# A change to a kernel

A Trainium2 kernel in Tile. Each change is traced through the code before it is run; then its result is given, and at the end why.

## The inputs

From the reference program:

~~~python
D_MODEL = 2048
BATCH = 1
SEQ = 256
DEPTH = 1
RWKV_WIDTH = 1024
RWKV_HEAD_DIM = 64
RWKV_HEADS = RWKV_WIDTH // RWKV_HEAD_DIM
DECAY_LORA = 64
ICLR_LORA = 64
GN_EPS = 64e-5
MOBA_WIDTH = 1024
MOBA_HEAD_DIM = 64
MOBA_HEADS = MOBA_WIDTH // MOBA_HEAD_DIM
MOBA_BLOCK = 256
MOBA_TOPK = 3
QUERY_CHUNK = 16
RMS_EPS = 1e-6
NEG_INF = -1e30
IN_SPLITS = (RWKV_WIDTH, RWKV_WIDTH, RWKV_WIDTH, RWKV_WIDTH, DECAY_LORA, ICLR_LORA,
             MOBA_WIDTH, MOBA_WIDTH, MOBA_WIDTH, MOBA_WIDTH, D_MODEL, D_MODEL)
IN_COLS = 4 * RWKV_WIDTH + DECAY_LORA + ICLR_LORA + 4 * MOBA_WIDTH + 2 * D_MODEL
kernel_name = "hybrid_rwkv7_moba_gated_block"
_first_inputs = setup_inputs
_narrow_inputs = setup_inputs
~~~

The reference program's inputs, by name, type and shape:

~~~text
x: float32 [1, 256, 2048]
norm_w: float32 [1, 2048]
w_in: float32 [1, 2048, 12416]
mu_r: float32 [1, 1024]
mu_k: float32 [1, 1024]
mu_v: float32 [1, 1024]
mu_w: float32 [1, 64]
mu_a: float32 [1, 64]
w0: float32 [1, 1024]
w_decay_up: float32 [1, 64, 1024]
a0: float32 [1, 1024]
w_iclr_up: float32 [1, 64, 1024]
k_k: float32 [1, 1024]
k_a: float32 [1, 1024]
r_k: float32 [1, 1024]
gn_w: float32 [1, 1024]
gn_b: float32 [1, 1024]
q_norm_w: float32 [1, 64]
k_norm_w: float32 [1, 64]
w_proj_rwkv: float32 [1, 1024, 2048]
w_proj_moba: float32 [1, 1024, 2048]
w_out: float32 [1, 2048, 2048]
~~~

## The kernel

This version passes the check below.

~~~python
import math
from contextlib import ExitStack
import concourse.bass as bass
import concourse.tile as tile
from concourse import mybir
from concourse.masks import make_identity
from concourse._compat import with_exitstack
F32 = mybir.dt.float32
F32R = mybir.dt.float32r
BF16 = mybir.dt.bfloat16
U8 = mybir.dt.uint8
AF = mybir.ActivationFunctionType
ALU = mybir.AluOpType
AX = mybir.AxisListType
P = 128
D = 2048
S = 256
KT = D // P
IN_COLS = 12416
GN_EPS = 64e-5
RMS_EPS = 1e-6
LAM = math.exp(-0.5)
C_R, C_K, C_V, C_ZA, C_WD = 0, 1024, 2048, 3072, 4096
C_Q, C_KQ, C_VQ, C_ZB = 4224, 5248, 6272, 7296
C_GA, C_GB = 8320, 10368
PV_NORM, PV_MUR, PV_MUK, PV_MUV, PV_W0, PV_A0 = 0, 16, 24, 32, 40, 48
PV_KK, PV_KA, PV_RK, PV_GW, PV_GB = 56, 64, 72, 80, 88
PV_MUWA, PV_QN, PV_KN, PV_N = 96, 97, 98, 99
@with_exitstack
def tile_hybrid_block(ctx: ExitStack, tc: tile.TileContext, x, pv, wdu, wau,
                      w_in, w_pr, w_pm, w_out, out):
    nc = tc.nc
    act, dve, pool, pe, sp = nc.scalar, nc.vector, nc.gpsimd, nc.tensor, nc.sync
    cp = ctx.enter_context(tc.tile_pool(name="cp", bufs=1))
    wp = ctx.enter_context(tc.tile_pool(name="wp", bufs=2))
    sb = ctx.enter_context(tc.tile_pool(name="sb", bufs=1))
    dp = ctx.enter_context(tc.tile_pool(name="dp", bufs=1, space=bass.MemoryType.DRAM))
    pm = ctx.enter_context(tc.tile_pool(name="pm", bufs=4, space=bass.MemoryType.PSUM))
    psd = ctx.enter_context(tc.tile_pool(name="psd", bufs=4, space=bass.MemoryType.PSUM))
    cnt = [0]
    def nm(s):
        cnt[0] += 1
        return f"{s}_{cnt[0]}"
    def T(tag, shape, dt=F32, bufs=1):
        return sb.tile(shape, dt, tag=tag, name=nm(tag), bufs=bufs)
    def PSM():
        return pm.tile([P, 512], F32, tag="pm", name=nm("pm"))
    def PSS():
        return psd.tile([P, 512], F32, tag="ps", name=nm("ps"))
    def C(name, shape, dt=F32):
        return cp.tile(shape, dt, tag=name, name=name)
    def f32(ap):
        return ap.bitcast(F32)
    xs = [[T(t, [P, 1024]) for t in row] for row in (("k", "cs"), ("a", "kk"))]
    def load_x(c0, c1):
        for t in range(2):
            sp.dma_start(xs[t][c0 // 1024][:, c0 % 1024:(c1 - 1) % 1024 + 1],
                         x[t * P:(t + 1) * P, c0:c1])
    load_x(0, 512)
    epsr = C("epsr", [P, 1])
    pool.memset(epsr, RMS_EPS)
    ident = C("ident", [P, P])
    make_identity(nc, ident)
    PV = C("pv", [P, PV_N])
    pool.dma_start(PV, pv)
    warm = C("warm", [P, 1])
    act.activation(warm, epsr, AF.Sqrt)
    epsg = C("epsg", [P, 1])
    pool.memset(epsg, GN_EPS)
    m2 = C("m2", [P, 2, 64], U8)
    mq = C("mq", [P, 2, P], U8)
    mtmp = T("LL1", [P, 3, P])
    mone = T("sg", [P, P])
    pool.memset(mone, 1.0)
    for i, (step, op) in enumerate(((1, ALU.is_gt), (1, ALU.is_ge), (-1, ALU.is_ge))):
        pool.affine_select(mtmp[:, i, :], mone, pattern=[[step, P]], compare_op=op, fill=0.0, base=0,
                           channel_multiplier=-step)
    for i in range(2):
        for p in range(2):
            sl = slice(64 * p, 64 * p + 64)
            dve.tensor_copy(m2[sl, i, :], mtmp[sl, i, sl])
    dve.tensor_copy(mq[:, 1, :], mtmp[:, 2, :])
    dve.tensor_copy(mq[:, 0, :], mone)
    bones = C("bones", [P, P], F32R)
    pool.memset(mone, 0.0)
    pool.memset(mone[0:64, 0:64], 1.0)
    pool.memset(mone[64:128, 64:128], 1.0)
    dve.tensor_copy(bones, mone)
    sel2 = C("sel2", [P, 2])
    pool.memset(sel2, 0.0)
    pool.memset(sel2[0:64, 0:1], 1.0)
    pool.memset(sel2[64:128, 1:2], 1.0)
    rst = C("rst", [P, 16, 65], BF16)
    pool.memset(rst, 1.0)
    pool.memset(rst[:, :, 0:1], 0.0)
    omu = C("omu", [P, 25])
    dve.tensor_scalar(omu[:, 0:24], PV[:, PV_MUR:PV_MUR + 24], -1.0, 1.0, ALU.mult, ALU.add)
    dve.tensor_scalar(omu[:, 24:25], PV[:, PV_MUWA:PV_MUWA + 1], -1.0, 1.0, ALU.mult, ALU.add)
    LL = [T(f"LL{p}", [P, 4, 4, 2, 64]) for p in range(2)]
    X64 = T("X64", [P, 16, 64])
    for ap in (LL[0], LL[1], X64):
        pool.memset(ap, 0.0)
    xh = C("xh", [P, KT, S], F32R)
    xl = C("xl", [P, KT, S], F32R)
    ssx = C("ssx", [P, 2, 2])
    rsx = C("rsx", [P, 2])
    rbc = C("rbc", [P, S])
    turned = {}
    def turn_x(*js):
        for j in js:
            turned[j] = pt = PSS()
            for t in range(2):
                for i in range(2):
                    k = 2 * j + i
                    pe.transpose(pt[:, i * S + t * P:i * S + (t + 1) * P],
                                 xs[t][k // 8][:, (k % 8) * P:(k % 8 + 1) * P], ident)
    def scale_hi(j, i):
        k = 2 * j + i
        act.activation(xh[:, k, :], turned[j][:, i * S:(i + 1) * S], AF.Identity,
                       scale=PV[:, PV_NORM + k:PV_NORM + k + 1])
    def scale_lo(j, i):
        k = 2 * j + i
        dve.scalar_tensor_tensor(xl[:, k, :], turned[j][:, i * S:(i + 1) * S],
                                 PV[:, PV_NORM + k:PV_NORM + k + 1], f32(xh[:, k, :]),
                                 ALU.mult, ALU.subtract)
    sqd = T("ep", [P, 1024])
    def square_x(t, hf):
        act.activation(sqd, xs[t][hf], AF.Square, accum_out=ssx[:, t, hf:hf + 1])
    def rms_x():
        dve.tensor_reduce(rsx, ssx, AX.X, ALU.add)
        act.activation(rsx, rsx, AF.Sqrt, bias=epsr, scale=1.0 / D)
        dve.reciprocal(rsx, rsx)
        pt = PSS()
        for t in range(2):
            pe.transpose(pt[:, t * P:(t + 1) * P], rsx[:, t:t + 1].to_broadcast([P, P]), ident)
        dve.tensor_copy(rbc, pt[:, 0:S])
    rbc2 = rbc.rearrange("p (o t) -> p o t", o=1).to_broadcast([P, 2, S])
    def normed(o, ps):
        dve.tensor_tensor(o.rearrange("p (f t) -> p f t", f=2), ps.rearrange("p (f t) -> p f t", f=2),
                          rbc2, ALU.mult)
    queue = []
    urgent = []
    done = set()
    def add_side(gen, mark=None):
        queue.append((gen, mark))
    def step(q):
        while q:
            gen, mark = q[0]
            try:
                next(gen)
                return
            except StopIteration:
                q.pop(0)
                if mark:
                    done.add(mark)
    def step_urgent():
        for gen in list(urgent):
            try:
                next(gen)
            except StopIteration:
                urgent.remove(gen)
    def pump():
        step_urgent()
        step(queue)
    def drain(mark=None):
        while (queue or urgent) and (mark is None or mark not in done):
            step_urgent()
            step(queue)
    jobs = []
    def split_hi(job, i=None):
        if not i:
            job["hi"] = wp.tile([P, 1024], F32R, tag="hi", name=nm("hi"), bufs=3)
            job["src"] = job["raw"][:, job["hf"] * 1024:(job["hf"] + 1) * 1024]
        c = slice(0, 1024) if i is None else slice(512 * i, 512 * i + 512)
        act.activation(job["hi"][:, c], job["src"][:, c], AF.Copy)
    def split_lo(job, i=None):
        if not i:
            job["lo"] = wp.tile([P, 1024], F32R, tag="lo", name=nm("lo"), bufs=3)
        c = slice(0, 1024) if i is None else slice(512 * i, 512 * i + 512)
        dve.tensor_tensor(job["lo"][:, c], job["src"][:, c], f32(job["hi"][:, c]), ALU.subtract)
    loads = []
    def emit_load(j):
        wsrc, r0, nk, c0, w = loads[j]["spec"]
        raw = wp.tile([P, 2048], F32, tag="raw", name=nm("raw"), bufs=2)
        loads[j]["raw"] = raw
        rv = raw.rearrange("p (k c) -> p k c", k=nk)
        cuts = (0, 1, 2, 4) if j == 0 else (0, 2, 4) if j < 3 else (0, nk)
        for ka, kb in zip(cuts, cuts[1:]):
            if j == 2 and ka:
                load_x(1536, 2048)
            sp.dma_start(rv[:, ka:kb, :],
                         wsrc[r0 + ka * P:r0 + kb * P, c0:c0 + w].rearrange("(k p) c -> p k c", p=P))
        if j < 2:
            load_x(*((512, 1024), (1024, 1536))[j])
    def chunk(wsrc, c0, w, kts, mm, post, pre=None, acc=None):
        nk = 2048 // w
        st = {}
        for b in range(kts // nk):
            ld = dict(spec=(wsrc, b * nk * P, nk, c0, w))
            loads.append(ld)
            for hf in range(2):
                jobs.append(dict(ld=len(loads) - 1, hf=hf, st=st, mm=mm, k0=b * nk + hf * nk // 2,
                                 nk=nk // 2, w=w, last=kts - 1, first=(b == 0 and hf == 0),
                                 end=(b == kts // nk - 1 and hf == 1), post=post, pre=pre))
    ordered = {mybir.EngineType.DVE, mybir.EngineType.Activation, mybir.EngineType.PE}
    def run_jobs(look):
        n = len(jobs)
        emitted = [0]
        def ensure(j):
            while emitted[0] <= j and emitted[0] < len(loads):
                emit_load(emitted[0])
                emitted[0] += 1
        def prep(i):
            jb = jobs[i]
            ensure(jb["ld"] + 1)
            jb["raw"] = loads[jb["ld"]]["raw"]
            if i >= KT // 2:
                split_hi(jb)
                split_lo(jb)
            elif i:
                split_hi(jb)
                scale_hi(i, 0)
                scale_hi(i, 1)
                split_lo(jb)
                scale_lo(i, 0)
                scale_lo(i, 1)
            else:
                for u in range(2):
                    split_hi(jb, u)
                    scale_hi(0, u)
                    split_lo(jb, u)
                    scale_lo(0, u)
        def run(i):
            jb = jobs[i]
            if jb["first"] and jb["pre"]:
                jb["pre"]()
            jb["mm"](jb)
            if jb["end"]:
                jb["post"](jb["st"])
            pump()
        wt = PSS()
        with tc.manual_schedule(engines=ordered):
            for _ in range(8):
                pe.transpose(wt[:, 0:P], ident, ident)
            for j, i, turns, sqs in ((None, 0, (0, 1), ()), (None, 1, (), ()), (0, 2, (2, 3), ()),
                                     (1, 3, (), ((0, 0), (1, 0))), (2, 4, (4, 5), ((0, 1), (1, 1))),
                                     (3, 5, (6, 7), ())):
                if j is not None:
                    run(j)
                turn_x(*turns)
                prep(i)
                for a in sqs:
                    square_x(*a)
        for i in range(6, n + look):
            if i < n:
                prep(i)
            if i == 6:
                rms_x()
            if i >= look:
                run(i - look)
    def mm_fm(mh, ml):
        def f(jb):
            st, w, nk = jb["st"], jb["w"], jb["nk"]
            nf = w // P
            if jb["first"]:
                st["ps"] = [PSM() for _ in range((nf + 1) // 2)]
            hi = jb["hi"].rearrange("p (k c) -> p k c", k=nk)
            lo = jb["lo"].rearrange("p (k c) -> p k c", k=nk)
            order = [(i, fi, (ps,)) for i, ps in ((0, 0), (0, 2), (0, 1), (1, 0), (1, 2), (1, 1)) for fi in range(nf)] if (
                jb is jobs[0]) else [(i, fi, (0, 1, 2)) for i in range(nk) for fi in range(nf)]
            for i, fi, passes in order:
                k = jb["k0"] + i
                o = st["ps"][fi // 2][:, (fi % 2) * S:(fi % 2 + 1) * S]
                cs = slice(fi * P, (fi + 1) * P)
                for ps in passes:
                    pe.matmul(o, (hi, hi, lo)[ps][:, i, cs], (mh, ml, mh)[ps](k),
                              start=(k == 0 and fi % 2 == 0 and ps == 0),
                              stop=(k == jb["last"] and ps == 2), skip_group_check=True)
        return f
    def mm_tm(sh, sl, cuts=((0, 0, 512), (1, 0, 512)), done=None):
        def f(jb):
            st, w, nk = jb["st"], jb["w"], jb["nk"]
            if jb["first"]:
                st["ps"] = [PSS() if i > 1 else PSM() for i in range(len(cuts))]
            hi = jb["hi"].rearrange("p (k c) -> p k c", k=nk)
            lo = jb["lo"].rearrange("p (k c) -> p k c", k=nk)
            order = [(i, q) for i in range(nk) for q in range(len(cuts))]
            for i, q in sorted(order, key=lambda e: e[1]) if jb is jobs[-1] else order:
                t, ca, cb = cuts[q]
                k = jb["k0"] + i
                o = st["ps"][q][:, 0:cb - ca]
                ts, cs, end = slice(t * P, (t + 1) * P), slice(ca, cb), k == jb["last"]
                pe.matmul(o, sh[:, k, ts], hi[:, i, cs], start=(k == 0), stop=False)
                pe.matmul(o, sh[:, k, ts], lo[:, i, cs], start=False, stop=False)
                pe.matmul(o, sl[:, k, ts], hi[:, i, cs], start=False, stop=end)
                if end and done:
                    done(o, t, ca, cb)
        return f
    fm_x = mm_fm(lambda k: xh[:, k, :], lambda k: xl[:, k, :])
    tm_x = mm_tm(xh, xl)
    R = [dict(), dict()]
    wa = C("wa", [P, S])
    xx = C("xx", [P, 4, S], F32R)
    def shift_post(key, tag, g, mu0, o0):
        def post(st):
            o = T(tag, [P, 4, S])
            for fi in range(4):
                if fi % 2 == 0:
                    tp = T("qsq", [P, 512])
                    normed(tp, st["ps"][fi // 2])
                ps = tp[:, (fi % 2) * S:(fi % 2 + 1) * S]
                col = 4 * g + fi
                act.activation(o[:, fi, :], ps, AF.Identity, scale=omu[:, o0 + col:o0 + col + 1])
                dve.scalar_tensor_tensor(o[:, fi, 1:S], ps[:, 0:S - 1],
                                         PV[:, mu0 + col:mu0 + col + 1], o[:, fi, 1:S],
                                         ALU.mult, ALU.add)
            R[g][key] = o
        return post
    def wa_post(st):
        ps = T("qsq", [P, S])
        dve.tensor_tensor(ps, st["ps"][0][:, 0:S], rbc, ALU.mult)
        act.activation(wa, ps, AF.Identity, scale=omu[:, 24:25])
        dve.scalar_tensor_tensor(wa[:, 1:S], ps[:, 0:S - 1], PV[:, PV_MUWA:PV_MUWA + 1],
                                 wa[:, 1:S], ALU.mult, ALU.add)
        act.activation(wa[0:64], wa[0:64], AF.Tanh)
        for i in range(2):
            src = wa[64 * i:64 * i + 64]
            for sl in (slice(0, 64), slice(64, 128)):
                act.activation(xx[sl, 2 * i, :], src, AF.Copy)
            for sl in (slice(0, 64), slice(64, 128)):
                dve.tensor_tensor(xx[sl, 2 * i + 1, :], src, f32(xx[64 * i:64 * i + 64, 2 * i, :]),
                                  ALU.subtract)
    def rsqrt_bc(n, eps_ap, scale):
        act.activation(n, n, AF.Sqrt, bias=eps_ap, scale=scale)
        dve.reciprocal(n, n)
    def head_sums(ps, parts, half):
        for i in range(2):
            fs = slice((2 * half + i) * S, (2 * half + i + 1) * S)
            for u in range(2):
                pe.matmul(ps[:, i * S:(i + 1) * S], bones, parts[u][:, fs], start=(u == 0),
                          stop=(u == 1))
    def rwkv_elem(g):
        r = R[g]
        lr = T("ep", [P, 2, 512])
        for i, src in enumerate((wdu, wau)):
            for sl in (slice(0, 64), slice(64, 128)):
                act.dma_start(lr[sl, i, :], src[:, g * 512:(g + 1) * 512])
        yield
        yield
        th = T("bk", [P, 2, 512], F32R)
        lw = T("lora", [P, 2, 512], F32R)
        act.activation(th[64:128], lr[64:128], AF.Copy)
        act.activation(lw[0:64], lr[0:64], AF.Copy)
        dve.tensor_tensor(lw[64:128], lr[64:128], f32(th[64:128]), ALU.subtract)
        yield
        sg = T("sg", [P, 4, 4, 65])
        a = T("a", [P, 4, S])
        pool.memset(sg[:, :, :, 0:1], 0.0)
        for half in range(2):
            pw, pa = PSS(), PSS()
            for i in range(2):
                fi = 2 * half + i
                col = 4 * g + fi
                fs = slice(fi * P, (fi + 1) * P)
                for j, ps in enumerate((pw, pa)):
                    o = ps[:, i * S:(i + 1) * S]
                    pe.matmul(o, lw[:, j, fs], xx[:, 2 * j, :], start=True, stop=False)
                    pe.matmul(o, lw[:, j, fs], xx[:, 2 * j + 1, :], start=False, stop=True)
                act.activation(sg[:, fi, :, 1:65],
                               pw[:, i * S:(i + 1) * S].rearrange("p (c t) -> p c t", c=4),
                               AF.Sigmoid, bias=PV[:, PV_W0 + col:PV_W0 + col + 1])
                act.activation(a[:, fi, :], pa[:, i * S:(i + 1) * S], AF.Sigmoid,
                               bias=PV[:, PV_A0 + col:PV_A0 + col + 1])
            yield
        cs = T("cs", [P, 16, 65])
        dve.tensor_tensor_scan(cs.rearrange("p a b -> p (a b)"), rst.rearrange("p a b -> p (a b)"),
                               sg.rearrange("p f c t -> p (f c t)"), 0.0, ALU.mult, ALU.add)
        yield
        cc = T("sg", [P, 16, 65])
        dve.tensor_tensor(cc, cs, cs[:, :, 32:33].to_broadcast([P, 16, 65]), ALU.subtract)
        yield
        ep = T("ep", [P, 4, 4, 65])
        em = T("cs", [P, 4, 4, 65])
        act.activation(ep.rearrange("p f c t -> p (f c) t"), cc, AF.Exp, scale=-LAM)
        act.activation(em.rearrange("p f c t -> p (f c) t"), cc, AF.Exp, scale=LAM)
        fac = T("fac", [P, 4, 3])
        dve.tensor_tensor(fac, ep[:, :, 0:3, 64], em[:, :, 1:4, 0], ALU.mult)
        r["fac"] = fac
        yield
        k = r["k"]
        kk = T("kk", [P, 4, S])
        sn = T("bk", [P, 2, 1024])
        sq = sn[:, 0, :].rearrange("p (f t) -> p f t", f=4)
        for fi in range(4):
            col = 4 * g + fi
            dve.tensor_scalar(kk[:, fi, :], k[:, fi, :], PV[:, PV_KK + col:PV_KK + col + 1], None,
                              ALU.mult)
        act.activation(sq, kk, AF.Square)
        yield
        pn = PSS()
        pn4 = pn[:, 0:16].rearrange("p (c f e) -> p c f e", c=2, f=4)
        for c in range(2):
            for fi in range(4):
                pe.matmul(pn4[:, c, fi, :], sq[:, fi, c * P:(c + 1) * P], sel2, start=True, stop=True)
        n = T("n", [P, 16])
        act.activation(n, pn[:, 0:16], AF.Sqrt)
        dve.tensor_scalar(n, n, 1e-12, None, ALU.max)
        dve.reciprocal(n, n)
        nx = sn[:, 1, :].rearrange("p (a b) -> p a b", b=64)
        dve.tensor_copy(nx, n.rearrange("p (a o) -> p a o", o=1).to_broadcast([P, 16, 64]))
        yield
        yield
        for half in range(2):
            pb = PSS()
            for i in range(2):
                fi = 2 * half + i
                for c in range(2):
                    pe.transpose(pb[:, i * S + c * P:i * S + (c + 1) * P],
                                 nx[:, c * 8 + 2 * fi:c * 8 + 2 * fi + 2, :].rearrange(
                                     "p a b -> p (a b)"), ident)
            v = kk[:, 2 * half:2 * half + 2, :].rearrange("p f t -> p (f t)")
            dve.tensor_tensor(v, v, pb, ALU.mult)
        yield
        ar = T("ar", [P, 4, 4, 2, 64])
        r["ar"], r["ep"] = ar, ep
        kk4 = kk.rearrange("p f (c t) -> p f c t", c=4)
        dve.tensor_tensor(ar[:, :, :, 0, :], kk4, ep[:, :, :, 0:64], ALU.mult)
        t1 = sq
        for fi in range(4):
            col = 4 * g + fi
            dve.tensor_scalar(t1[:, fi, :], a[:, fi, :], -1.0, PV[:, PV_KA + col:PV_KA + col + 1],
                              ALU.add, ALU.mult)
        yield
        dve.scalar_tensor_tensor(k, t1, 1.0, k, ALU.add, ALU.mult)
        yield
        dve.scalar_tensor_tensor(a, kk, -1.0, a, ALU.mult, ALU.mult)
        yield
        bk = T("bk", [P, 4, 4, 2, 64])
        r["bk"] = bk
        a4 = a.rearrange("p f (c t) -> p f c t", c=4)
        k4 = k.rearrange("p f (c t) -> p f c t", c=4)
        for p in range(2):
            sl = slice(64 * p, 64 * p + 64)
            dve.tensor_tensor(bk[sl, :, :, p, :], a4[sl], em[sl, :, :, 1:65], ALU.mult)
            pool.tensor_tensor(bk[sl, :, :, 1 - p, :], k4[sl], em[sl, :, :, 1:65], ALU.mult)
            yield
    def rwkv_r(g):
        r = R[g]
        rr, k, ep, ar, bk = r["r"], r["k"], r["ep"], r["ar"], r["bk"]
        dve.tensor_tensor(ar[:, :, :, 1, :], rr.rearrange("p f (c t) -> p f c t", c=4),
                          ep[:, :, :, 1:65], ALU.mult)
        yield
        for fi in range(4):
            col = 4 * g + fi
            dve.scalar_tensor_tensor(rr[:, fi, :], rr[:, fi, :], PV[:, PV_RK + col:PV_RK + col + 1],
                                     k[:, fi, :], ALU.mult, ALU.mult)
        yield
        rv = rr.rearrange("p f t -> p (f t)")
        rh, rl = T("a", [P, 1024], F32R), T("cs", [P, 1024], F32R)
        act.activation(rh, rv, AF.Copy)
        dve.tensor_tensor(rl, rv, f32(rh), ALU.subtract)
        r["rr"] = (rh, rl)
        yield
        for fi in range(4):
            pss = [PSS() for _ in range(2)]
            for c in range(4):
                for p in range(2):
                    sl = slice(64 * p, 64 * p + 64)
                    pe.matmul(pss[p][:, c * P:(c + 1) * P],
                              bk[sl, fi, c].rearrange("p a t -> p (a t)"),
                              ar[sl, fi, c].rearrange("p a t -> p (a t)"), start=True, stop=True)
            for p in range(2):
                dve.copy_predicated(
                    LL[p][:, fi].rearrange("p c a t -> p c (a t)"),
                    m2.rearrange("p a t -> p (a t)").rearrange("p (o t) -> p o t", o=1)
                    .to_broadcast([P, 4, P]),
                    pss[p].rearrange("p (c t) -> p c t", c=4))
            yield
        G = T("sg", [64, 32, 32])
        gd = dp.tile([4, 4, 4, 32, 32], F32, tag="gd", name=nm("gd"))
        for b in range(4):
            h = b % 2
            for fi in range(4):
                act.dma_start(gd[b, fi].rearrange("c s t -> s c t"),
                              LL[b // 2][32 * b:32 * b + 32, fi, :, 0, 32 * h:32 * h + 32])
        act.dma_start(G, gd.rearrange("b f c s t -> (b f c) s t"))
        Ti = T("kk", [64, 32, 32])
        pool.memset(Ti, 0.0)
        pool.memset(Ti.rearrange("p a b -> p (a b)")[:, 0:1024:33], 1.0)
        r["G"], r["Ti"] = G, Ti
    def inverse(g):
        r = R[g]
        G, Ti = r["G"], r["Ti"]
        for j in range(31):
            nt = 31 - j
            tmp = T("tmp", [64, 256], bufs=2)
            tv = tmp[:, 0:nt * (j + 1)].rearrange("p (t s) -> p t s", t=nt)
            gcol = G[:, j, j + 1:32].rearrange("p (t o) -> p t o", o=1)
            trow = Ti[:, j:j + 1, 0:j + 1]
            dve.tensor_tensor(tv, gcol.to_broadcast([64, nt, j + 1]),
                              trow.to_broadcast([64, nt, j + 1]), ALU.mult)
            dst = Ti[:, j + 1:32, 0:j + 1]
            dve.tensor_tensor(dst, dst, tv, ALU.add)
            if j % 2:
                yield
        td = dp.tile([4, 16, 32, 32], F32, tag="td", name=nm("td"))
        act.dma_start(td.rearrange("b h t s -> (b h) t s"), Ti)
        DB = T("cs", [P, 2, 16, 32])
        Dn = DB[:, 0]
        r["DB"] = DB
        for b in range(4):
            act.dma_start(Dn[32 * b:32 * b + 32], td[b].rearrange("h t s -> t h s"))
        for _ in range(5):
            yield
    def merge(g):
        r = R[g]
        Dn, BT = r["DB"][:, 0], r["DB"][:, 1]
        for b in range(4):
            dve.transpose(X64[32 * b:32 * b + 32, :, 32 * (b % 2):32 * (b % 2) + 32],
                          Dn[32 * b:32 * b + 32])
        yield
        pbt = [PSS() for _ in range(2)]
        for i in range(2):
            lo, hi = slice(64 * i, 64 * i + 32), slice(64 * i + 32, 64 * i + 64)
            for fi in range(4):
                for c in range(4):
                    hc = fi * 4 + c
                    pe.matmul(pbt[i][hi, hc * 32:hc * 32 + 32], LL[i][lo, fi, c, 0, 32:64],
                              Dn[lo, hc, :], start=True, stop=True)
            act.activation(BT[hi].rearrange("p a b -> p (a b)"), pbt[i][hi, :], AF.Copy)
        yield
        px = [PSS() for _ in range(2)]
        for i in range(2):
            lo, hi = slice(64 * i, 64 * i + 32), slice(64 * i + 32, 64 * i + 64)
            for hc in range(16):
                pe.matmul(px[i][lo, hc * 32:hc * 32 + 32], BT[hi, hc, :], X64[hi, hc, 32:64],
                          start=True, stop=True)
            act.activation(X64[lo, :, 32:64], px[i][lo, :].rearrange("p (a b) -> p a b", b=32),
                           AF.Copy)
        yield
    yaT = C("yaT", [P, 8, S])
    def rwkv_tr(g):
        r = R[g]
        v, bk, rr = r["v"], r["bk"], r["r"]
        UV = T("UV", [P, 4, 2, 4, 64])
        BK = T("BK", [P, 3, 512])
        r["UV"], r["BK"] = UV, BK
        pool.memset(UV[0:64, :, 0], 0.0)
        pool.memset(UV[64:128, :, 1], 0.0)
        for cp_ in range(2):
            ps = PSS()
            for fi in range(4):
                pe.transpose(ps[:, fi * P:(fi + 1) * P], v[:, fi, cp_ * P:(cp_ + 1) * P], ident)
            p4 = ps.rearrange("q (f p e) -> q f p e", f=4, p=2)
            for cc in range(2):
                sl = slice(64 * cc, 64 * cc + 64)
                for p in range(2):
                    so = slice(64 - 64 * p, 128 - 64 * p)
                    act.activation(UV[so, 2 * cp_ + cc, p], p4[sl, :, p, :], AF.Copy)
            yield
        for half in range(2):
            ps = PSS()
            fs = slice(2 * half, 2 * half + 2)
            head_sums(ps, r["rr"], half)
            ya = yaT[:, 4 * g + 2 * half:4 * g + 2 * half + 2, :]
            dve.tensor_tensor(ya.rearrange("p f t -> p (f t)"),
                              v[:, fs, :].rearrange("p f t -> p (f t)"), ps, ALU.mult)
            for i in range(2):
                col = 4 * g + 2 * half + i
                dve.tensor_scalar(ya[:, i, :], ya[:, i, :], PV[:, PV_GB + col:PV_GB + col + 1], None,
                                  ALU.add)
            yield
        for c in range(3):
            ps = PSS()
            for fi in range(4):
                pe.transpose(ps[:, fi * P:(fi + 1) * P],
                             bk[:, fi, c].rearrange("p a t -> p (a t)"), ident)
            act.activation(BK[:, c, :], ps, AF.Copy)
            yield
    def zipped(a, b):
        live = [a, b]
        while live:
            for x in list(live):
                try:
                    next(x)
                except StopIteration:
                    live.remove(x)
            if live:
                yield
    def rwkv_mid(g):
        yield
        yield from zipped(inverse(g), rwkv_tr(g))
        yield from merge(g)
    def chunk_sums(ps, c0, c, which, UV, ar, St):
        for fi in range(4):
            for p in range(2):
                pe.matmul(ps[64 * p:64 * p + 64, c0 + 64 * fi:c0 + 64 * fi + 64],
                          LL[p][:, fi, c, which, :], UV[:, c, p, fi, :], start=(fi == 0),
                          stop=(c == 0), skip_group_check=True)
        if c:
            for fi in range(4):
                for p in range(2):
                    sl = slice(64 * p, 64 * p + 64)
                    pe.matmul(ps[sl, c0 + 64 * fi:c0 + 64 * fi + 64], ar[sl, fi, c, which, :],
                              St[sl, fi, :], start=False, stop=True, skip_group_check=True)
    def rwkv_v(g):
        r = R[g]
        ar, UV, BK, fac = r["ar"], r["UV"], r["BK"], r["fac"]
        heads = [(p, fi, slice(64 * p, 64 * p + 64), slice(64 * fi, 64 * fi + 64))
                 for fi in range(4) for p in range(2)]
        St = None
        for c in range(4):
            ps = PSS()
            Zs = T("Zs", [P, 256])
            chunk_sums(ps, 0, c, 0, UV, ar, St)
            act.activation(Zs, ps[:, 0:256], AF.Copy)
            yield
            ps = PSS()
            for p, fi, sl, cols in heads:
                pe.matmul(ps[sl, cols], X64[sl, fi * 4 + c, :], Zs[sl, cols], start=True, stop=True)
            for p in range(2):
                sl = slice(64 * p, 64 * p + 64)
                act.activation(UV[sl, c, p], ps[sl, 0:256].rearrange("q (f e) -> q f e", f=4),
                               AF.Copy)
            yield
            nSt = None
            if c < 3:
                ps = PSS()
                for p, fi, sl, cols in heads:
                    pe.matmul(ps[sl, cols], BK[:, c, fi * P + 64 * p:fi * P + 64 * p + 64],
                              UV[:, c, p, fi, :], start=True, stop=True)
                nSt = T("St", [P, 4, 64], bufs=2)
                ps4 = ps[:, 0:256].rearrange("p (f v) -> p f v", f=4)
                if c:
                    dve.tensor_tensor(nSt, St, ps4, ALU.add)
                    ps4 = nSt
                dve.tensor_tensor(nSt, ps4, fac[:, :, c:c + 1].to_broadcast([P, 4, 64]), ALU.mult)
            if c % 2 == 0:
                py = PSS()
            chunk_sums(py, (c % 2) * 256, c, 1, UV, ar, St)
            St = nSt
            if c % 2:
                urgent.append(group_norm(g, c // 2, py))
            yield
    def group_norm(g, cp_, py):
        py8 = py.rearrange("p (h e) -> p h e", h=8)
        st = T("st", [P, 2, 8])
        def bc(ap, n=P, h=8):
            return ap.rearrange("p (h o) -> p h o", o=1).to_broadcast([n, h, 64])
        dve.tensor_reduce(st[:, 0, :], py8, AX.X, ALU.add)
        dve.tensor_scalar(st[:, 0, :], st[:, 0, :], 1.0 / 64, None, ALU.mult)
        YY = T("a", [P, 2, 8, 64])
        Y, y2 = YY[:, 0], YY[:, 1]
        dve.tensor_tensor(Y, py8, bc(st[:, 0, :]), ALU.subtract)
        act.activation(y2, Y, AF.Square)
        yield
        dve.tensor_reduce(st[:, 1, :], y2, AX.X, ALU.add)
        rsqrt_bc(st[:, 1, :], epsg, 1.0 / 64)
        yield
        Yt = y2.rearrange("p (f q) e -> p f q e", f=4)
        for p in range(2):
            for cc in range(2):
                sl, so = slice(64 * p, 64 * p + 64), slice(64 * cc, 64 * cc + 64)
                dve.tensor_tensor(Yt[so, :, p, :], Y[sl, 4 * cc:4 * cc + 4, :],
                                  bc(st[sl, 1, 4 * cc:4 * cc + 4], 64, 4), ALU.mult)
        yield
        yield
        ps = PSS()
        Yf = y2.rearrange("p h e -> p (h e)")
        for fi in range(4):
            pe.transpose(ps[:, fi * P:(fi + 1) * P], Yf[:, fi * P:(fi + 1) * P], ident)
        for fi in range(4):
            ya = yaT[:, 4 * g + fi, cp_ * P:(cp_ + 1) * P]
            dve.scalar_tensor_tensor(ya, ps[:, fi * P:(fi + 1) * P],
                                     PV[:, PV_GW + 4 * g + fi:PV_GW + 4 * g + fi + 1], ya,
                                     ALU.mult, ALU.add)
        yield
    M = [dict(), dict()]
    oT = C("oT", [P, 8, S])
    def qk_post(key, g):
        tag = ("qn", "kn")["qk".index(key)]
        def trans(qn):
            qT = T(tag, [P, 4, S])
            M[g][key] = qT
            w = PV[:, PV_QN:PV_QN + 1] if key == "q" else PV[:, PV_KN:PV_KN + 1]
            yield
            yield
            yield
            for half in range(2):
                ps = PSS()
                for i in range(2):
                    fi = 2 * half + i
                    for t in range(2):
                        pe.transpose(ps[:, i * S + t * P:i * S + (t + 1) * P],
                                     qn[:, t, fi * P:(fi + 1) * P], ident)
                act.activation(qT[:, 2 * half:2 * half + 2, :].rearrange("p f t -> p (f t)"), ps,
                               AF.Identity, scale=w)
            yield
        def post(st):
            qn = T("qkn", [P, 2, 512])
            ss = T("ss" + key, [P, 2, 8])
            for t in range(2):
                sq = T("qsq", [P, 512])
                act.activation(sq, st["ps"][t], AF.Square, scale=rsx[:, t:t + 1])
                dve.tensor_reduce(ss[:, t, :], sq.rearrange("p (h e) -> p h e", h=8), AX.X, ALU.add)
            ssf = ss.rearrange("p t h -> p (t h)")
            rsqrt_bc(ssf, epsr, 1.0 / 64)
            for t in range(2):
                dve.tensor_scalar(ss[:, t, :], ss[:, t, :], rsx[:, t:t + 1], None, ALU.mult)
            for t in range(2):
                dve.tensor_tensor(qn[:, t, :].rearrange("p (h e) -> p h e", h=8),
                                  st["ps"][t].rearrange("p (h e) -> p h e", h=8),
                                  ss[:, t, :].rearrange("p (h o) -> p h o", o=1).to_broadcast(
                                      [P, 8, 64]), ALU.mult)
            urgent.append(trans(qn))
        return post
    def vq_post(g):
        def post(st):
            vq = T("vq", [P, 2, 512])
            for t in range(2):
                act.activation(vq[:, t, :], st["ps"][t], AF.Identity, scale=rsx[:, t:t + 1])
            M[g]["v"] = vq
        return post
    def moba(g):
        q, k, v = M[g]["q"], M[g]["k"], M[g]["v"]
        smt = [T(t, [P, 2, 512]) for t in ("sg", "cs")]
        for ap in smt:
            pool.memset(ap, -1e30)
        yield
        prs = T("bk", [P, 2, 2, 512])
        pts = T("ar", [P, 2, 2, 4, P])
        us = [dict(u=u, nh=2 if u else 4, nk=S if u else P) for u in range(3)]
        halves = [slice(0, 64), slice(64, 128)]
        po = []
        def logits(w):
            u, nh, nk = w["u"], w["nh"], w["nk"]
            pss = [PSS() for _ in range(2)]
            for i in range(nh):
                fi = i if u == 0 else 2 * (u - 1) + i
                for p, rows in enumerate(halves):
                    pe.matmul(pss[p][:, i * nk:(i + 1) * nk],
                              q[rows, fi, 0:P] if u == 0 else q[rows, fi, P:S],
                              k[rows, fi, 0:nk], start=True, stop=True)
            if u == 0:
                mask = mq[:, 1:2, :].to_broadcast([P, 4, P])
            else:
                mask = mq.rearrange("p a t -> p (a t)").rearrange(
                    "p (o t) -> p o t", o=1).to_broadcast([P, 2, S])
            w["Pr"], w["sum"] = [], []
            for p in range(2):
                sm = smt[u > 0][:, p, :].rearrange("p (a b) -> p a b", a=nh)
                dve.copy_predicated(sm, mask, pss[p].rearrange("p (f t) -> p f t", f=nh))
                mx = T("mx", [P, 4], bufs=2)
                dve.tensor_reduce(mx[:, 0:nh], sm, AX.X, ALU.max)
                dve.tensor_scalar(mx[:, 0:nh], mx[:, 0:nh], -0.125, None, ALU.mult)
                Pr = prs[:, u % 2, p, :].rearrange("p (a b) -> p a b", a=nh)
                sums = T("smx", [P, 4], bufs=4)
                for i in range(nh):
                    act.activation(Pr[:, i, :], sm[:, i, :], AF.Exp, scale=0.125,
                                   bias=mx[:, i:i + 1], accum_out=sums[:, i:i + 1])
                w["Pr"].append(Pr)
                w["sum"].append(sums)
        def normal(w, p):
            nh, nk, sums, Pr = w["nh"], w["nk"], w["sum"][p], w["Pr"][p]
            dve.reciprocal(sums[:, 0:nh], sums[:, 0:nh])
            dve.tensor_tensor(Pr, Pr, sums[:, 0:nh].rearrange(
                "p (h o) -> p h o", o=1).to_broadcast([P, nh, nk]), ALU.mult)
        def turn(w, p):
            ps = PSS()
            for i in range(4):
                pe.transpose(ps[:, i * P:(i + 1) * P],
                             prs[:, w["u"] % 2, p, i * P:(i + 1) * P], ident)
            act.activation(pts[:, w["u"] % 2, p].rearrange("p a t -> p (a t)"), ps, AF.Copy)
        def pv(w):
            u = w["u"]
            pt = pts[:, u % 2]
            if u < 2:
                po.append(PSS())
            o = po[-1]
            for i in range(4 if u == 0 else 2):
                fi = i if u == 0 else 2 * (u - 1) + i
                for b in range(1 if u == 0 else 2):
                    for p, rows in enumerate(halves):
                        col = slice(fi * P + 64 * p, fi * P + 64 * p + 64)
                        pe.matmul(o[rows, fi * P:(fi + 1) * P], v[:, b, col],
                                  pt[:, p, i if u == 0 else 2 * i + b, :],
                                  start=(b == 0), stop=(b == (u > 0)), skip_group_check=True)
            if u != 1:
                t = slice(0, P) if u == 0 else slice(P, S)
                act.activation(oT[:, 4 * g:4 * g + 4, t], o.rearrange("p (f t) -> p f t", f=4),
                               AF.Copy)
        logits(us[0])
        yield
        for n in range(3):
            normal(us[n], 0)
            normal(us[n], 1)
            if n < 2:
                logits(us[n + 1])
            yield
            turn(us[n], 0)
            yield
            turn(us[n], 1)
            yield
            pv(us[n])
            yield
    gates = {}
    gslots = []
    def gate_post(key, i):
        def post(st):
            if not gates:
                for tag, n in (("LL0", 4), ("LL1", 4), ("X64", 2), ("UV", 4), ("a", 2)):
                    gt = T(tag, [P, n, 512])
                    gslots.extend(gt[:, u, :] for u in range(n))
            for j in range(2):
                gt = gslots.pop(0)
                normed(gt, st["ps"][j])
                act.activation(gt, gt, AF.Sigmoid)
                gates[key, 2 * i + j] = gt
        return post
    ysp = {}
    zsil = {}
    def z_post(key, i, tag):
        def post(st):
            zs = T(tag, [P, 2, 512])
            zsil[key, i] = zs
            for j in range(2):
                sg = T("qsq", [P, 512])
                normed(zs[:, j, :], st["ps"][j])
                act.activation(sg, zs[:, j, :], AF.Sigmoid)
                dve.tensor_tensor(zs[:, j, :], zs[:, j, :], sg, ALU.mult)
        return post
    def y_split(key, src):
        for i in range(2):
            tags = ((("qn", "kn"), ("vq", "v")), (("bk",), ("BK", "ep")))["ba".index(key)][i]
            if len(tags) == 1:
                yy = T(tags[0], [P, 2, 4, S], F32R)
                yh, yl = yy[:, 0], yy[:, 1]
            else:
                yh, yl = T(tags[0], [P, 4, S], F32R), T(tags[1], [P, 4, S], F32R)
            ysp.setdefault((key, "h"), []).append(yh)
            ysp.setdefault((key, "l"), []).append(yl)
            y = src[:, 4 * i:4 * i + 4, :].rearrange("p f t -> p (f t)")
            zs = zsil[key, i].rearrange("p a t -> p (a t)")
            hv, lv = yh.rearrange("p f t -> p (f t)"), yl.rearrange("p f t -> p (f t)")
            dve.tensor_tensor(y, y, zs, ALU.mult)
            act.activation(hv, y, AF.Copy)
            yield
            dve.tensor_tensor(lv, y, f32(hv), ALU.subtract)
            yield
    def fm_y(key):
        return mm_fm(lambda k: ysp[key, "h"][k // 4][:, k % 4, :],
                     lambda k: ysp[key, "l"][k // 4][:, k % 4, :])
    mrg = {}
    def pb_post(i):
        def post(st):
            mt = T(("ar", "sg")[i % 2], [P, 2, 512])
            for j in range(2):
                m1 = mt[:, j, :]
                dve.tensor_tensor(m1, gates["b", 2 * i + j], st["ps"][j], ALU.mult)
                mrg[i, j] = m1
        return post
    mh_t, ml_t = [], []
    def pa_post(i):
        def post(st):
            if not mh_t:
                mh_t.append(cp.tile([P, KT, S], F32R, tag="xh", name="mgh"))
                ml_t.append(cp.tile([P, KT, S], F32R, tag="xl", name="mgl"))
            mt = T(("cs", "kk")[i % 2], [P, 2, 512])
            for j in range(2):
                m = mt[:, j, :]
                dve.tensor_tensor(m, gates["a", 2 * i + j], st["ps"][j], ALU.mult)
                dve.tensor_tensor(m, m, mrg[i, j], ALU.add)
                f0 = 4 * i + 2 * j
                hv = mh_t[0][:, f0:f0 + 2, :].rearrange("p f t -> p (f t)")
                lv = ml_t[0][:, f0:f0 + 2, :].rearrange("p f t -> p (f t)")
                act.activation(hv, m, AF.Copy)
                dve.tensor_tensor(lv, m, f32(hv), ALU.subtract)
        return post
    def out_pre(i, st_x):
        def pre():
            xt = T(("k", "r")[i % 2], [P, 2, 512])
            for t in range(2):
                xr = xt[:, t, :]
                act.dma_start(xr, x[t * P:(t + 1) * P, i * 512:(i + 1) * 512])
                st_x[t] = xr
        return pre
    def out_done(i, st_x):
        def done(ps, t, ca, cb):
            o = st_x[t][:, ca:cb]
            dve.tensor_tensor(o, o, ps, ALU.add)
            (act if t and not ca else sp).dma_start(
                out[t * P:(t + 1) * P, i * 512 + ca:i * 512 + cb], o)
        return done
    def out_mm(cuts, done):
        return lambda jb: mm_tm(mh_t[0], ml_t[0], cuts, done)(jb)
    def then(post, *gens):
        def f(st):
            post(st)
            for gen, mark in gens:
                add_side(gen, mark)
        return f
    def need(mark):
        return lambda: drain(mark)
    def with_need(mark, post):
        def f(st):
            drain(mark)
            post(st)
        return f
    for g in range(2):
        c = 512 * g
        chunk(w_in, C_K + c, 512, KT, fm_x, shift_post("k", "k", g, PV_MUK, 8))
        post = shift_post("r", "r", g, PV_MUR, 0)
        if g == 0:
            chunk(w_in, C_WD, 128, KT, fm_x, then(wa_post, (rwkv_elem(0), "e0")))
        else:
            post = then(post, (rwkv_elem(1), "e1"))
        chunk(w_in, C_R + c, 512, KT, fm_x, then(post, (rwkv_r(g), f"r{g}")))
        vp = then(shift_post("v", "v", g, PV_MUV, 16), (rwkv_mid(g), f"i{g}"), (rwkv_v(g), f"v{g}"))
        chunk(w_in, C_V + c, 512, KT, fm_x, with_need("v0", vp) if g else vp)
        qp = qk_post("q", g)
        chunk(w_in, C_Q + c, 512, KT, tm_x, with_need("m0", qp) if g else qp)
        chunk(w_in, C_KQ + c, 512, KT, tm_x, qk_post("k", g))
        chunk(w_in, C_VQ + c, 512, KT, tm_x, then(vq_post(g), (moba(g), f"m{g}")))
    for i in range(2):
        chunk(w_in, C_ZB + 512 * i, 512, KT, fm_x, z_post("b", i, ("k", "r")[i]))
    for i in range(2):
        post = z_post("a", i, ("qkn", "lora")[i])
        if i == 1:
            post = then(post, (y_split("b", oT), None), (y_split("a", yaT), "y"))
        chunk(w_in, C_ZA + 512 * i, 512, KT, fm_x, post)
    for ki, key in enumerate("ab"):
        for i in range(4):
            chunk(w_in, (C_GA if key == "a" else C_GB) + 512 * i, 512, KT, fm_x,
                  with_need("v1", gate_post(key, i)))
    for i in range(4):
        chunk(w_pm, 512 * i, 512, 8, fm_y("b"), pb_post(i), pre=need("y"))
        chunk(w_pr, 512 * i, 512, 8, fm_y("a"), pa_post(i))
    for i in range(4):
        sx = {}
        cuts = ((0, 0, 512), (1, 0, 256), (1, 256, 512)) if i == 3 else ((0, 0, 512), (1, 0, 512))
        chunk(w_out, 512 * i, 512, KT, out_mm(cuts, out_done(i, sx)), lambda st: None,
              pre=out_pre(i, sx))
    run_jobs(2)
    drain()
_W = ["w_in", "w_proj_rwkv", "w_proj_moba", "w_out"]
def kernel(**inputs):
    import numpy as np
    import concourse.bacc as bacc
    from concourse.bass_utils import run_bass_kernel_spmd
    a = {k: np.ascontiguousarray(v) for k, v in inputs.items()}
    def cols(name):
        return a[name].reshape(-1, P).T
    pv = np.concatenate(
        [cols(n) for n in ("norm_w", "mu_r", "mu_k", "mu_v", "w0", "a0", "k_k", "k_a", "r_k",
                            "gn_w", "gn_b")]
        + [np.concatenate([a["mu_w"].reshape(-1), a["mu_a"].reshape(-1)]).reshape(P, 1)]
        + [np.concatenate([a[n].reshape(-1)] * 2).reshape(P, 1) for n in ("q_norm_w", "k_norm_w")],
        axis=1)
    feeds = {
        "x": a["x"].reshape(S, D),
        "pv": np.ascontiguousarray(pv),
        "w_decay_up": a["w_decay_up"].reshape(64, 1024),
        "w_iclr_up": a["w_iclr_up"].reshape(64, 1024),
        "w_in": a["w_in"].reshape(D, IN_COLS),
        "w_proj_rwkv": a["w_proj_rwkv"].reshape(1024, D),
        "w_proj_moba": a["w_proj_moba"].reshape(1024, D),
        "w_out": a["w_out"].reshape(D, D),
    }
    nc = bacc.Bacc("TRN2", target_bir_lowering=False, num_devices=1)
    arrays, args = {}, []
    for name, v in feeds.items():
        arrays[f"in_{name}_dram"] = v
        args.append(nc.dram_tensor(f"in_{name}_dram", v.shape, mybir.dt.from_np(v.dtype),
                                   kind="ExternalInput").ap())
    args.append(nc.dram_tensor("out_0_dram", (S, D), F32, kind="ExternalOutput").ap())
    with tile.TileContext(nc, schedule_with_timeline_sim=True) as tc:
        tile_hybrid_block(tc, *args)
    r = run_bass_kernel_spmd(nc, [arrays], core_ids=[0])
    return r.results[0]["out_0_dram"].reshape(1, S, D)
~~~

## The check

Each version is built for the chip and then run in the instruction-level simulator with its race detector on. The run must end, and the outputs must be finite and agree with the reference within bounds. A version can fail by a data race, a semaphore race, a deadlock, NaN or inf, wrong values, a read of memory that it has not written, or a refusal by the build. The simulator fills memory that was never written with NaN and refuses most reads of bytes that still belong to an earlier tile. Tile gives a tile its slot at its first write; tiles of one tag take their slots in the order in which the code first writes them, while other ready work may be reordered; a deadlock over slots is found when the kernel is built.

## Change 1, to the kernel above

~~~diff
--- before.py
+++ after.py
@@ -397,29 +397,20 @@
                               ALU.mult)
         act.activation(sq, kk, AF.Square)
         yield
-        pn = PSS()
-        pn4 = pn[:, 0:16].rearrange("p (c f e) -> p c f e", c=2, f=4)
-        for c in range(2):
-            for fi in range(4):
-                pe.matmul(pn4[:, c, fi, :], sq[:, fi, c * P:(c + 1) * P], sel2, start=True, stop=True)
-        n = T("n", [P, 16])
-        act.activation(n, pn[:, 0:16], AF.Sqrt)
-        dve.tensor_scalar(n, n, 1e-12, None, ALU.max)
-        dve.reciprocal(n, n)
-        nx = sn[:, 1, :].rearrange("p (a b) -> p a b", b=64)
-        dve.tensor_copy(nx, n.rearrange("p (a o) -> p a o", o=1).to_broadcast([P, 16, 64]))
-        yield
+        sqv = sq.rearrange("p f t -> p (f t)")
+        sqh, sql = T("v", [P, 1024], F32R), sn[:, 1, :]
+        act.activation(sqh, sqv, AF.Copy)
+        sql = T("ar", [P, 1024], F32R)
+        dve.tensor_tensor(sql, sqv, f32(sqh), ALU.subtract)
         yield
         for half in range(2):
-            pb = PSS()
-            for i in range(2):
-                fi = 2 * half + i
-                for c in range(2):
-                    pe.transpose(pb[:, i * S + c * P:i * S + (c + 1) * P],
-                                 nx[:, c * 8 + 2 * fi:c * 8 + 2 * fi + 2, :].rearrange(
-                                     "p a b -> p (a b)"), ident)
+            pn = PSS()
+            head_sums(pn, (sqh, sql), half)
+            n = sn[:, 1, 512 * half:512 * half + 512]
+            act.activation(n, pn, AF.Sqrt)
+            dve.tensor_scalar(n, n, 1e-12, None, ALU.max)
             v = kk[:, 2 * half:2 * half + 2, :].rearrange("p f t -> p (f t)")
-            dve.tensor_tensor(v, v, pb, ALU.mult)
+            dve.tensor_tensor(v, v, n, ALU.divide)
         yield
         ar = T("ar", [P, 4, 4, 2, 64])
         r["ar"], r["ep"] = ar, ep
~~~

### Trace

1. The diff has one hunk, in `rwkv_elem`, after `act.activation(sq, kk, AF.Square)` and its yield.
- Removed: the PSUM tile `pn` with its eight fp32 matmuls against `sel2`, the tile `n` of tag "n", the broadcast `nx` in `sn[:, 1, :]`, eight transposes into `pb`, and one yield.
- Added: `sqh = T("v", [P, 1024], F32R)`, `sql = T("ar", [P, 1024], F32R)`, and their split from `sq`.
- Added per half: one PSS tile filled by `head_sums`, a Sqrt into `sn[:, 1, 512*half:...]`, a max with 1e-12, and a divide into `kk`.
- The binding `sql = sn[:, 1, :]` is replaced before any use.

2. Arithmetic. `bones` is block-diagonal ones, 64 by 64 twice. `head_sums(pn, (sqh, sql), half)` contracts partitions, so each partition of a head receives the sum over that head's 64 channels. For half 0, i=0 reads columns 0..255 and i=1 reads 256..511; half 1 reads 512..1023. The flattened `kk[:, 2*half:2*half+2, :]` is 512 columns in the same order (f, t). The divisor is max(sqrt(sum), 1e-12), the reciprocal of the old factor. Hi plus lo carries the precision of `sq`. Hi is nonnegative and lo is small, so a sum slightly below zero would need all squares near zero; the values point nowhere wrong.

3. PSUM groups. In `head_sums` each 256-column range gets start then stop, one after the other. The second start clears bits in the bank, but the first range is already complete, so no partial sum is lost. 512 fp32 fill one 2 KiB bank exactly. `pn` is read by ACT into SBUF, and the DVE divide has both inputs in SBUF, both starting at partition 0.

4. `sn[:, 1, :]` as `n`. `sn` has shape [P, 2, 1024] under tag "bk"; plane 1 was the old `nx` and nothing else reads it. ACT writes each half before DVE reads it. `t1 = sq` uses plane 0 after the split has read it. Closed.

5. Tag "ar". `sql` is written first and last read by the second half's `head_sums`; `ar` is first written after the following yield. With one slot, `ar` waits for those matmuls, which do not need `ar`. For g=1 the older holders are group 0's `ar`, read by `rwkv_v(0)`, and `pts` of `moba(0)`. Both generators stand ahead of `rwkv_elem(1)` in the FIFO `queue`, so their readers are coded earlier. This place closes.

6. Tag "v", one slot. The other user is `shift_post("v", "v", g, ...)`, whose tile goes to `R[g]["v"]` and is read in `rwkv_tr(g)`. Does any such tile live across `sqh`? The order follows from the pumps, one per job. Chunks of width 512 with KT=16 give 8 jobs; the C_WD chunk gives 2. Group 0 is then K 0-7, WD 8-9, R 10-17, V 18-25, Q 26-33, KQ 34-41, VQ 42-49. Group 1 is K 50-57, R 58-65, V 66-73, Q 74-81.

7. Group 0. `rwkv_elem(0)` joins at job 9 and is stepped in the same job. The yields before `sqh` are 2 at the top, 1, 2 in the half loop, then scan, cc, fac, square, which is 9. The tenth step, at job 18, writes `sqh`; job 19 reads it. `shift_post` for v runs at job 25, so its tile follows `sqh` and waits only for earlier readers. Group 0 closes.

8. Group 1, counting queue steps. The new `rwkv_elem` has 16 yields: jobs 9 to 24. `rwkv_r(0)` has 7: jobs 25 to 31. `rwkv_mid(0)` has 1 + 20 + 3 = 24: jobs 32 to 55. `rwkv_v(0)` has 12: jobs 56 to 67. `moba(0)` has 2 + 12 = 14: jobs 68 to 81. `rwkv_elem(1)`, queued at job 65, stands behind all of these.

9. At job 73 the V chunk's post runs as `with_need("v0", vp)`. The mark "v0" was set at job 68, so nothing is drained and `shift_post` writes `R[1]["v"]` into the "v" slot. At that moment `moba(0)` is still running and `rwkv_elem(1)` has not begun. At job 81 `with_need("m0", qp)` drains until "m0" is marked, and that step enters `rwkv_elem(1)` for the first time. Its tenth step, which writes `sqh`, comes about nine pumps later, near job 90. So in code order: v of group 1 is written, then `sqh` is written under the same tag, then `rwkv_tr(1)` reads v.

10. Could an off-by-few count save it? "v" would have to be written after `rwkv_elem(1)` reached its tenth step, but the "v0" need does not cover "e1", and `moba(0)` alone takes 14 steps after job 67. The gap between job 73 and about job 90 is far wider than a miscount.

11. Consequence. The slot holding `R[1]["v"]` is released only after all its accessors, including `pe.transpose(ps[:, fi * P:...], v[:, fi, ...], ident)` and the DVE product with `v[:, fs, :]` in `rwkv_tr(1)`. `sqh`'s first write, `act.activation(sqh, sqv, AF.Copy)`, waits for that release. Can those reads go ahead? The product needs `head_sums(ps, r["rr"], half)`. `rl` there takes tag "cs", whose earlier tile `em` is read by the `bk` products, which read `a`, updated from `kk`, which is divided by `n` from `pn`, which needs `sqh`. The PSS tiles of `rwkv_tr(1)` also follow `pn` in tag "ps" order. The chain closes on itself: `sqh` waits for v, and v's last reader waits for `sqh`. Reordering ready work cannot help, as none of these is ready.

12. Remaining places: the dropped yield shifts side work by one pump and nothing depends on that; `sel2` is left written and unread, and tag "n" vanishes. The operand dtypes follow the split already used for `rh, rl`.

13. Weighing: the values, banks and "ar" reuse trace cleanly. The "v" reuse is a circular slot wait in group 1 on every schedule, and it would be met while Tile allocates slots, before any simulated value exists. Forecast: deadlock found at the build.

Verdict before the run: it deadlocks (chance of passing: 4 in 100).

### Result

The version deadlocked.

~~~text
DeadlockException: Deadlock detected!
Tile kk_534_3895 (needed by I-3896, InstMemset from kernel.py::479) is waiting for a slot of tag 'kk' of pool 'sb' (bufs=1); all of that tag's slots are held by kk_465_3419.
Tile v_474_3457 (needed by I-3458, InstActivation from kernel.py::402) is waiting for a slot of tag 'v' of pool 'sb' (bufs=1); all of that tag's slots are held by v_387_2988.
Tile k_545_3975 (needed by I-3977, InstTensorTensor from kernel.py::139) is waiting for a slot of tag 'k' of pool 'sb' (bufs=1); all of that tag's slots are held by k_295_2186.
Tile r_592_4309 (needed by I-4311, InstTensorTensor from kernel.py::139) is waiting for a slot of tag 'r' of pool 'sb' (bufs=1); all of that tag's slots are held by r_337_2594.
Tile pm_600_4330 (needed by I-4332, InstMatmult from kernel.py::276) is waiting for a slot of tag 'pm' of pool 'pm' (bufs=4); all of that tag's slots are held by pm_508_3654, pm_509_3655, pm_554_4005, pm_555_4006.
Tile raw_608_4396 (needed by I-4397, InstDMACopy from kernel.py::191) is waiting for a slot of tag 'raw' of pool 'wp' (bufs=2); all of that tag's slots are held by raw_585_4245, raw_597_4324.
Tile hi_604_4362 (needed by I-4363, InstActivation from kernel.py::175) is waiting for a slot of tag 'hi' of pool 'wp' (bufs=3); all of that tag's slots are held by hi_586_4247, hi_590_4281, hi_598_4326.
If the tiles on a line above must be live at the same time, raise bufs= for their tag or give some of them another tag.
  line 967, in kernel: with tile.TileContext(nc, schedule_with_timeline_sim=True) as tc:
~~~

## Trying a fix

Steps 9 and 11 found this: `v_474`, needed by the activation at line 402, is `sqh`, and `v_387`, holding the one slot of tag "v", is group 1's value tile. `sqh` needs a slot free in both groups; "sg" is idle between `cc` and `G`.

~~~diff
--- before.py
+++ after.py
@@ -399,5 +399,5 @@
         yield
         sqv = sq.rearrange("p f t -> p (f t)")
-        sqh, sql = T("v", [P, 1024], F32R), sn[:, 1, :]
+        sqh, sql = T("sg", [P, 1024], F32R), sn[:, 1, :]
         act.activation(sqh, sqv, AF.Copy)
         sql = T("ar", [P, 1024], F32R)
~~~

The two exponentials that read `cc` are coded before `sqh`, and `G` comes later in `rwkv_r`, after `head_sums` has read `sqh`. `moba(0)` stands ahead of `rwkv_elem(1)` in the queue, so its "sg" tile is finished with. The slot already holds 1040 fp32 values per partition and 1024 fit. What remains is a fault the deadlock hid, such as the never-run `ALU.divide` or the split sums' accuracy; neither looks likely. Chance of passing: 85 in 100.

The patched version was refused by the build.

~~~text
DOES NOT COMPILE: (TensorTensor: I-950)Source Kernel "kernel:"File "kernel.py",line 413 [INTERNAL_ERROR] [NCC_IXCG966] Instruction engine check failed (DVE)
 6# 0x0000557951F0759B in bin/walrus_driver
[cut]
~~~

### A second try, on top of the first

The deadlock is gone, so moving `sqh` to "sg" cured the first fault; code generation now shows one that it hid. The message names TensorTensor I-950 at line 413 and says that its engine check failed on DVE. Counted from `act.activation(sqh, sqv, AF.Copy)`, line 402 in the first message, line 413 is `dve.tensor_tensor(v, v, n, ALU.divide)`. Its operands are fp32 SBUF views of 512 columns, like those of accepted products, so the divide operation is the likely ground of refusal. The change introduced it in place of a reciprocal and a multiply. A repair has to supply the same quotient with accepted operations: `dve.reciprocal(n, n)` after the max, then `ALU.mult`. No other printed line uses `ALU.divide`.

~~~diff
--- before.py
+++ after.py
@@ -411,5 +411,6 @@
             dve.tensor_scalar(n, n, 1e-12, None, ALU.max)
             v = kk[:, 2 * half:2 * half + 2, :].rearrange("p f t -> p (f t)")
-            dve.tensor_tensor(v, v, n, ALU.divide)
+            dve.reciprocal(n, n)
+            dve.tensor_tensor(v, v, n, ALU.mult)
         yield
         ar = T("ar", [P, 4, 4, 2, 64])
~~~

Both operations occur in the passing kernel on fp32 SBUF tiles, and `n` is already clamped to at least 1e-12, so the reciprocal is finite. The in-place form matches the old one, and each half of plane 1 is written before it is read. No tile or yield is added, so the slot order that now builds stays. What is left is the untested accuracy of the hi and lo sums, which follow the `rh`, `rl` pattern; that risk is small. Chance of passing: 92 in 100.

The patched version passed the check.

The last run confirms both mends together and bears out that the divide was what the build refused; the patched version was not run on a chip. The patch cures both faults and adds no order with the "v" tile. It gives up the single divide, but keeps the `head_sums` path. A tag of its own for `sqh` would also break the circle, if SBUF has room. The first forecast's "neither looks likely" proved wrong about `ALU.divide`.

## Why change 1 failed

The deciding rule is the stated Tile behaviour: a tile of a `bufs=1` tag takes the slot at its first write, in code order, once all accessors of the tile before are done. In the passing kernel `rwkv_elem` never took tag "v"; it used `pn`, `n` and `nx`. The second rule comes from the two runs: the build refused `ALU.divide` in this DVE `tensor_tensor` and took a reciprocal and `ALU.mult` on the same operands.

On a chip. The build stops while the instructions are being ordered, so no program exists and nothing reaches a chip.

The trace in hindsight. Steps 8, 9 and 11 decided it. Recounted: 16, 7, 24, 12 and 14 yields fill jobs 9 to 24, 25 to 31, 32 to 55, 56 to 67 and 68 to 81. The drain at job 81 takes the first step of `rwkv_elem(1)` and that job's pump the second, so the tenth falls at job 89, which fits "near job 90".

One statement is false: step 6 calls `shift_post` the other user of tag "v", but `y_split("b", oT)` also takes it for its second `yl`. That tile is written after both groups' value tiles and both `sqh` tiles, so the forecast is unchanged.

The trace did not examine whether `ALU.divide` is legal in `tensor_tensor`. The deadlock hid that fault, and the first try's run met it at code generation. The "ar" reuse closed in step 5 also stands in the patched version, which passed.

To carry over. When a change gives a scratch tile the tag of a single-slot tile written by another code path, count the side-queue steps for each loop pass, and check that no reader of the older tile depends on the new scratch. Here group 0 is safe and group 1 is not. Check also that the engine takes each operation that the change brings in, since a deadlock found earlier in the build can hide a refusal.
